# Two-layer adaptive-norm trunk: pooling mixer, causal attention, convolutional gated feed-forward

A Trainium2 kernel in Tile, and a series of changes to it. Each change is traced through the code, then its result is given.

The kernel keeps 256 tokens transposed in `xT` and runs two layers: a windowed pooling mixer in the first, causal attention with a bucketed position bias in the second, each followed by a gated feed-forward with a three-tap convolution. The weights of `steps` arrive in `raw` tiles by DMA, are split into `hi` and `lo` halves by the scalar and vector engines, and wait in `pending` until `run_half` issues their matmuls. `group_T` forms each product from three matmuls (hi by hi, hi by lo, lo by hi) that accumulate in PSUM banks. One list, `events`, fixes the code order of loads, splits, modulation work and hooks. Semaphores come from the dependencies between tiles, and each tag shares a fixed number of slots.

## The inputs

The reference program's inputs, by name, type and shape:

~~~text
x: float32 [1, 256, 2048]
c: float32 [1, 2048]
norm_g: float32 [2, 2, 2048]
w_ada: float32 [2, 2048, 12288]
b_ada: float32 [2, 12288]
pool_w: float32 [1, 4, 512, 512]
pool_scale: float32 [1, 2048]
w_qkv: float32 [1, 2048, 6144]
w_o: float32 [1, 2048, 2048]
rel_table: float32 [32, 16]
w_up: float32 [2, 2048, 11264]
conv_w: float32 [2, 3, 11264]
conv_b: float32 [2, 11264]
w_down: float32 [2, 5632, 2048]
final_g: float32 [2048]
~~~

## The kernel

This version passes the check below.

~~~python
import math
from contextlib import ExitStack
import concourse.bass as bass
import concourse.tile as tile
from concourse import mybir
from concourse.masks import make_identity
from concourse._compat import with_exitstack
F32 = mybir.dt.float32
F32R = mybir.dt.float32r
I32 = mybir.dt.int32
AF = mybir.ActivationFunctionType
ALU = mybir.AluOpType
AX = mybir.AxisListType
PSUM = bass.MemoryType.PSUM
P = 128
EPS = 1e-6
NEG = -1e30
WINDOWS = (2, 4, 8, 16)
BUCKETS = 32
MAX_DIST = 128
def bucket_starts():
    exact = BUCKETS // 2
    def bucket(n):
        if n < exact:
            return n
        big = exact + int(math.log(n / exact) / math.log(MAX_DIST / exact) * (BUCKETS - exact) + 1e-9)
        return min(big, BUCKETS - 1)
    of = [bucket(n) for n in range(4 * MAX_DIST)]
    return [next((n for n, b in enumerate(of) if b >= want), 1 << 20) for want in range(BUCKETS)]
class InOrder:
    def __init__(self, tc, engine):
        self._tc, self._engine, self.on = tc, engine, False
    def __getattr__(self, name):
        call = getattr(self._engine, name)
        def issue(*args, **kwargs):
            ins = call(*args, **kwargs)
            return self._tc.keep_in_program_order(ins) if self.on else ins
        return issue if callable(call) else call
@with_exitstack
def trunk(ctx: ExitStack, tc: tile.TileContext, x, c, norm_g, w_ada, b_ada, pool_w, pool_scale, w_qkv, w_o,
          rel_table, w_up, conv_w, conv_b, w_down, final_g, out):
    nc = tc.nc
    pe, ve, ac = (InOrder(tc, e) for e in (nc.tensor, nc.vector, nc.scalar))
    _, S, D = x.shape
    L = w_ada.shape[0]
    F = w_down.shape[1]
    KD = D // P
    KF = F // P
    H = rel_table.shape[1]
    NT = S // P
    SCALE = float(P) ** -0.5
    C = 512
    S2 = 2 * S
    Q = 32
    const = ctx.enter_context(tc.tile_pool(name="const", bufs=1))
    wp = ctx.enter_context(tc.tile_pool(name="wp", bufs=1))
    work = ctx.enter_context(tc.tile_pool(name="work", bufs=1))
    psum = ctx.enter_context(tc.tile_pool(name="psum", bufs=1, space=PSUM))
    dram = ctx.enter_context(tc.tile_pool(name="dram", bufs=1, space=bass.MemoryType.DRAM))
    PE_BLOCKS = ((2, 5, 8, 11, 14), (3, 7, 11, 15), (2, 4, 6, 9, 11, 13, 15), (2, 5, 7, 10, 13, 15), ())
    RAW, HB, LAG, T4, PRIO = 5, 4, 2, 6, 1000
    def raw_tile(name):
        return wp.tile([P, 4 * C], F32, tag="raw", name=name, bufs=RAW)
    def bank(name):
        return psum.tile([P, C], F32, tag="mm", name=name, bufs=6)
    def aux(name):
        return psum.tile([P, C], F32, tag="aux", name=name, bufs=2)
    def wt(shape, tag, bufs, name, dt=F32):
        return work.tile(shape, dt, tag=tag, bufs=bufs, name=name)
    ident = const.tile([P, P], F32, name="ident")
    make_identity(nc, ident)
    ones = const.tile([P, P], F32, name="ones")
    nc.gpsimd.memset(ones, 1.0)
    same = const.tile([P, P], F32, name="same")
    for q in range(4):
        src = ident if q == 0 else same
        ve.tensor_tensor(same[:, 0:Q], src[:, 0:Q], ident[:, q * Q:(q + 1) * Q], op=ALU.add if q else ALU.max)
    for q in range(1, 4):
        ve.tensor_copy(same[:, q * Q:(q + 1) * Q], same[:, 0:Q])
    mean_c = const.tile([P, 1], F32, name="mean_c")
    nc.gpsimd.memset(mean_c, 1.0 / D)
    eps_c = const.tile([P, 1], F32, name="eps_c")
    nc.gpsimd.memset(eps_c, EPS)
    def rows_of(ap1):
        return ap1.rearrange("(k p) -> k p", p=P)
    def load_rows(name, rows, parts, eng):
        tiles = []
        for done in range(0, rows, P):
            n = min(P, rows - done)
            r = wt([P, P], "vec", 4, f"{name}_r{done}")
            for lo, cnt, src in parts:
                a, b = max(lo, done), min(lo + cnt, done + n)
                if a < b:
                    eng.dma_start(r[a - done:b - done, :], src[a - lo:b - lo, :])
            tiles.append((done, n, r))
        return tiles
    def to_columns(name, rows, tiles):
        t = const.tile([P, rows], F32, name=name)
        for done, n, r in tiles:
            ps = aux(f"{name}_p{done}")
            pe.transpose(ps[:, :n], r[:n, :], ident[:n, :n])
            ve.tensor_copy(t[:, done:done + n], ps[:, :n])
        return t
    c_rows = load_rows("cT", KD, [(0, KD, rows_of(c[0]))], nc.sync)
    xn = []
    for t in range(NT):
        r = wt([P, D], "act", 4, f"x{t}")
        nc.sync.dma_start(r, x[0, t * P:(t + 1) * P, :])
        xn.append(r)
    cond = const.tile([P, KD], F32, name="cond")
    ac.activation(cond, to_columns("cT", KD, c_rows), AF.Silu)
    xT = const.tile([P, KD, S], F32, name="xT")
    NV = 2 * L * KD
    NB = 6 * KD
    v_parts = [(i * KD, KD, rows_of(norm_g[i // 2, i % 2])) for i in range(2 * L)]
    v_parts += [(NV, KD, rows_of(pool_scale[0])), (NV + KD, KD, rows_of(final_g))]
    v_rows = load_rows("vecs", NV + 2 * KD, v_parts, nc.scalar)
    b_rows = load_rows("bT", L * NB, [(l * NB, NB, rows_of(b_ada[l])) for l in range(L)], nc.scalar)
    def transposed(j, name):
        ps = aux(name)
        for jj in range(2):
            for t in range(NT):
                pe.transpose(ps[:, jj * S + t * P:jj * S + (t + 1) * P],
                                    xn[t][:, (j + jj) * P:(j + jj + 1) * P], ident)
        return ps
    def g_of(l, i):
        return vT[:, (2 * l + i) * KD:(2 * l + i + 1) * KD]
    def b_of(l, ch):
        return bT[:, l * NB + ch * KD:l * NB + (ch + 1) * KD]
    conv_c = {}
    def load_conv(l):
        nf = 2 * KF
        srcs = [(f"cw{l}{j}", conv_w[l, j]) for j in range(3)] + [(f"cb{l}", conv_b[l])]
        rows = [(n, load_rows(n, nf, [(0, nf, rows_of(v))], nc.gpsimd)) for n, v in srcs]
        for j, (n, r) in enumerate(rows):
            conv_c[l, j] = to_columns(n, nf, r)
    mod = const.tile([P, L, 6, KD], F32, name="mod")
    gsc = const.tile([P, L, 2, KD], F32, name="gsc")
    gate1 = const.tile([P, KD], F32, name="gate1")
    ada = {}
    def mod_done(l, ch, j0, n, sums):
        js = slice(j0, j0 + n)
        m = mod[:, l, ch, js]
        if len(sums.shape) == 2:
            ve.tensor_tensor(m, sums, b_of(l, ch)[:, js], op=ALU.add)
        else:
            for q in range(4):
                ps = slice(q * Q, (q + 1) * Q)
                ve.tensor_tensor(m[ps, :], sums[ps, :, q], b_of(l, ch)[ps, js], op=ALU.add)
        if ch in (1, 4):
            ve.scalar_tensor_tensor(gsc[:, l, ch // 3, js], m, 1.0, g_of(l, ch // 3)[:, js],
                                           op0=ALU.add, op1=ALU.mult)
        if (l, ch) == (0, 2):
            ve.tensor_tensor(gate1[:, js], m, pool_s[:, js], op=ALU.mult)
        if (l, ch) == (0, 5):
            acts["ready"] = True
            run_waiting()
    def ada_load(l, ch, k):
        def load():
            r = raw_tile(f"wa{l}_{ch}_{k}")
            nc.sync.dma_start(r, w_ada[l, k * P:(k + 1) * P, ch * D:(ch + 1) * D])
            return r
        return load
    def ada_add(l, ch, k, r):
        if (l, ch) not in ada:
            ada[l, ch] = wt([P, D], "acc", 1, f"acc{l}_{ch}")
            ve.tensor_scalar(ada[l, ch], r, cond[:, k:k + 1], None, op0=ALU.mult)
        else:
            a = ada[l, ch]
            ve.scalar_tensor_tensor(a, r, cond[:, k:k + 1], a, op0=ALU.mult, op1=ALU.add)
    def ada_side(l, ch, k):
        def use(r):
            if k == 0:
                run_folds()
            ada_add(l, ch, k, r)
            if k < KD - 1:
                return
            a = ada[l, ch]
            cols = wt([P, 4 * KD], "cols", 2, f"cols{l}_{ch}")
            def fold(i):
                t = wt([P, S], "pt", 3, f"turn{l}_{ch}_{i}")
                ve.transpose(t, a[:, i * S:(i + 1) * S])
                ve.tensor_reduce(cols[:, i * S // Q:(i + 1) * S // Q], t.rearrange("p (b c) -> p b c", c=Q), AX.X, ALU.add)
            def finish():
                ps = aux(f"modc{l}_{ch}")
                pe.matmul(ps[:, :4 * KD], same, cols, start=True, stop=True)
                mod_done(l, ch, 0, KD, ps[:, :4 * KD].rearrange("p (k q) -> p k q", q=4))
            folds.extend([lambda i=i: fold(i) for i in range(D // S)] + [lambda: defer(6, finish)])
        return use
    def slice_load(ch, s, q, pair):
        nk, w = (2, 2) if pair else (4, 1)
        def load():
            r = raw_tile(f"ws{ch}_{s}_{q}")
            rows = w_ada[0, q * nk * P:(q + 1) * nk * P, :].rearrange("(k p) d -> p k d", p=P)
            for j in range(w):
                c0 = (ch + j) * D + s * C
                nc.sync.dma_start(r.rearrange("p (k j c) -> p k j c", k=nk, j=w)[:, :, j, :], rows[:, :, c0:c0 + C])
            return r
        return load
    def slice_use(ch, s, q, pair):
        on_pe = PE_BLOCKS[ch if ch < 3 else 3 if s == 0 else 4]
        nk, w = (2, 2) if pair else (4, 1)
        def use(r):
            if q == 0:
                ada["n"] = ada.get("n", -1) + 1
                if ada["n"] == 0:
                    ada["acc"] = wt([P, D], "acc", 1, "accs")
                if on_pe:
                    ada["row"] = [bank(f"row{ch}_{s}_{j}") for j in range(w)]
            odd = ada["n"] % 2
            a, row = (ada["acc"][:, i * w * C:(i + 1) * w * C] for i in ((odd, 1 - odd) if pair else (odd, 2 + odd)))
            ps = ada.get("row")
            with tc.high_priority(offset=PRIO):
                for kk in range(nk):
                    k = nk * q + kk
                    rk = r[:, kk * w * C:(kk + 1) * w * C]
                    if k in on_pe:
                        for j in range(w):
                            pe.matmul(ps[j][0:1, :], cond[:, k:k + 1], rk[:, j * C:(j + 1) * C], start=(k == on_pe[0]),
                                      stop=(k == on_pe[-1]))
                    elif k == 0:
                        ac.activation(a, rk, AF.Copy, scale=cond[:, k:k + 1])
                    else:
                        ve.scalar_tensor_tensor(a, rk, cond[:, k:k + 1], a, op0=ALU.mult, op1=ALU.add)
            if nk * (q + 1) == KD:
                with tc.high_priority(offset=2 * PRIO):
                    if on_pe:
                        for j in range(w):
                            ac.activation(row[0:1, j * C:(j + 1) * C], ps[j][0:1, :], AF.Copy)
                    ps = ada["ps", ch, s] = aux(f"mods{ch}_{s}")
                    for j in range(4 * w):
                        pe.matmul(ps[:, j:j + 1], a[:, j * P:(j + 1) * P], ones[:, 0:1], start=(j == 0), stop=not on_pe,
                                  skip_group_check=True)
                    for j in range(4 * w if on_pe else 0):
                        pe.matmul(ps[:, j:j + 1], row[0:1, j * P:(j + 1) * P], ones[0:1, 0:1], start=False, stop=True,
                                  skip_group_check=True)
        return use
    def slice_events(ch, s, pair):
        return [(slice_load(ch, s, q, pair), slice_use(ch, s, q, pair)) for q in range(8 if pair else 4)]
    def slice_done(ch, s, pair):
        ps = ada.pop(("ps", ch, s))
        for j in range(2 if pair else 1):
            mod_done(0, ch + j, 4 * s, 4, ps[:, 4 * j:4 * j + 4])
    sq = {}
    def squares(j0, n, first, apart=False):
        s = wt([P, n, S], "t4", T4, f"sq{j0}")
        ac.activation(s[:, :n, :], xT[:, j0:j0 + n, :], AF.Square)
        if first:
            sq["a"] = wt([P, S], "sqa", 1, f"sqa{j0}")
            sq["sum"] = [sq["a"]]
            ve.tensor_copy(sq["a"], s[:, 0, :])
        if apart:
            sq["sum"] += [s[:, i, :] for i in range(n)]
            return
        a = sq["a"]
        for i in range(1 if first else 0, n):
            ve.tensor_tensor(a, a, s[:, i, :], op=ALU.add)
    def mean_tokens():
        ps = aux("ms")
        for i, a in enumerate(sq["sum"]):
            for t in range(NT):
                pe.matmul(ps[:, t:t + 1], a[:, t * P:(t + 1) * P], mean_c, start=(i + t == 0),
                          stop=(i == len(sq["sum"]) - 1), skip_group_check=True)
        return ps[:, :NT]
    def rstd_tokens(m):
        s = wt([P, NT], "st", 8, "st_s")
        ac.activation(s, m, AF.Sqrt, bias=eps_c)
        mh = wt([P, NT], "st", 8, "st_h")
        ve.tensor_scalar(mh, m, EPS, -0.5, op0=ALU.add, op1=ALU.mult)
        r = wt([P, NT], "st", 8, "st_r")
        ve.reciprocal(r, s)
        q = wt([P, NT], "st", 8, "st_q")
        for t in range(NT):
            ve.scalar_tensor_tensor(q[:, t:t + 1], r[:, t:t + 1], mh[:, t:t + 1], r[:, t:t + 1], op0=ALU.mult,
                                    op1=ALU.mult)
        r2 = wt([P, NT], "st", 8, "st_r2")
        ve.scalar_tensor_tensor(r2, q, 1.5, r, op0=ALU.add, op1=ALU.mult)
        return r2
    def root_ready():
        d = wt([P, 1], "st", 8, "st_d")
        ac.activation(d, mean_c, AF.Sqrt)
    def rstd_row(m):
        r = rstd_tokens(m)
        ps = aux("rrow")
        for t in range(NT):
            pe.matmul(ps[:, t * P:(t + 1) * P], r[:, t:t + 1].to_broadcast([P, P]), ident, start=(t == 0), stop=True,
                      skip_group_check=True)
        return ps[:, :S]
    def split(dst, j0, n, src):
        hi = dst[:, j0:j0 + n, 0:S]
        ac.activation(hi, src, AF.Copy)
        ve.tensor_tensor(dst[:, j0:j0 + n, S:S2], src, hi.bitcast(F32), op=ALU.subtract)
    hs = {}
    def new_h(name):
        hs["h"] = const.tile([P, KD, S2], F32R, name=name, tag="h")
    def scaled(dst, src, l, i, j, vec):
        a, b = gsc[:, l, i, j:j + 1], mod[:, l, 3 * i, j:j + 1]
        if vec:
            ve.tensor_scalar(dst, src, a, b, op0=ALU.mult, op1=ALU.add)
        else:
            ac.activation(dst, src, AF.Identity, bias=b, scale=a)
    def h_block(l, i, j):
        sh = mod[:, l, 3 * i, j:j + 1]
        t = wt([P, S], "pt", 3, f"ht{l}{i}_{j}")
        (ve.scalar_tensor_tensor(t, xT[:, j, :], gsc[:, l, i, j:j + 1], sq["row"], op0=ALU.mult,
                                            op1=ALU.mult))
        hi = hs["h"][:, j, 0:S]
        (ac.activation(hi, t, AF.Identity, bias=sh))
        return lambda: (ve.scalar_tensor_tensor(hs["h"][:, j, S:S2], t, sh, hi.bitcast(F32), op0=ALU.add,
                                                           op1=ALU.subtract))
    def h_blocks(l, i, j0, n):
        rest = None
        for j in range(j0, j0 + n):
            nxt = h_block(l, i, j)
            if rest:
                rest()
            rest = nxt
        rest()
    def norm_h(l, i):
        with tc.high_priority(offset=PRIO):
            sq["row"] = rstd_row(mean_tokens())
            new_h(f"h{l}_{i}")
            h_blocks(l, i, 0, 4)
        for j in range(4, KD, 2):
            ahead.extend([lambda j=j: h_blocks(l, i, j, 2)] + [None] * REST)
    steps = []
    hooks = {}
    tasks = []
    ahead = []
    deferred = []
    folds = []
    groups = [0]
    def after(i, f):
        hooks.setdefault(i, []).append(f)
    def run_folds():
        while folds:
            folds.pop(0)()
    def defer(halves, f):
        deferred.append([halves, f])
    def task(f, group=math.inf):
        tasks.append((group, f))
    def run_tasks(n=1, upto=-1):
        while tasks and (n > 0 or any(g <= upto for g, _ in tasks)):
            tasks.pop(0)[1]()
            n -= 1
    def new_group():
        groups[0] += 1
        run_tasks(0, groups[0] - 3)
        return groups[0]
    def group_T(src, nk, c0, rhs, done, name, home=None, each=None):
        box = {}
        def part(f):
            return box["a"][f // 2][:, (f % 2) * S:(f % 2 + 1) * S]
        def home_part(f):
            return home()[:, f * S:(f + 1) * S]
        def to_home(k0):
            def add(b, ps):
                o = home()[:, b * C:(b + 1) * C]
                if k0 == 0:
                    ac.activation(o, ps, AF.Copy)
                else:
                    ve.tensor_tensor(o, o, ps, op=ALU.add)
            def adds(banks=box["a"]):
                for b, ps in enumerate(banks):
                    add(b, ps)
                if k0 == nk - 4:
                    done(home_part, math.inf)
            defer(2, adds)
        def products(f, k, hi, lo):
            o = part(f)
            first = k % 4 if home else k
            for kk in range(2):
                h, w = rhs(k + kk), slice(f * P, (f + 1) * P)
                pe.matmul(o, hi[:, kk, w], h[:, 0:S], start=(first + kk == 0 and f % 2 == 0), stop=False,
                                 skip_group_check=True)
                pe.matmul(o, hi[:, kk, w], h[:, S:S2], start=False, stop=False, skip_group_check=True)
                pe.matmul(o, lo[:, kk, w], h[:, 0:S], start=False,
                                 stop=(k + kk == nk - 1 or (home is not None and first + kk == 3)),
                                 skip_group_check=True)
        def use_of(k0):
            def use(half, hi, lo):
                if half == 0 and (k0 == 0 or home):
                    box["g"] = math.inf if home else new_group()
                    box["a"] = [bank(f"{name}_{b}") for b in range(2)]
                if k0 < nk - 4 and not home:
                    for f in range(4):
                        products(f, k0 + 2 * half, hi, lo)
                elif half == 0:
                    box["h"] = (hi, lo)
                else:
                    for f in range(4):
                        products(f, k0, *box["h"])
                        products(f, k0 + 2, hi, lo)
                        if each and f % 2:
                            each(part, f - 1)
                    if home:
                        to_home(k0)
                    elif done:
                        done(part, box["g"])
            return use
        return [(src, k, c0, use_of(k)) for k in range(0, nk, 4)]
    acts = {}
    waiting = []
    def run_waiting():
        while waiting:
            task(waiting.pop(0))
    def conv_task(o, part, group, f, l, j, then=None):
        def go():
            u = part(f)
            ac.activation(o[:, f, :], u, AF.Identity, bias=conv_c[l, 3][:, j:j + 1],
                                 scale=conv_c[l, 2][:, j:j + 1])
            for back in (1, 2):
                ve.scalar_tensor_tensor(o[:, f, back:S], u[:, 0:S - back], conv_c[l, 2 - back][:, j:j + 1],
                                               o[:, f, back:S], op0=ALU.mult, op1=ALU.add)
            if then:
                then()
        task(go, group)
    def residual(part, f, g, j):
        ve.scalar_tensor_tensor(xT[:, j, :], part(f), g[:, j:j + 1], xT[:, j, :], op0=ALU.mult, op1=ALU.add)
    def updated(part, g, og, f):
        j = og * 4 + f
        def go():
            for i in range(2):
                residual(part, f + i, g, j + i)
                if j == KD - 2:
                    squares(j + i, 1, False, True)
        def go2():
            squares(j, 2, j == 0, j == KD - 4)
        if j >= KD - 4:
            go()
            if j < KD - 2:
                go2()
        else:
            defer(2, go)
            defer(3, go2)
    def h_of(k):
        return hs["h"][:, k, :]
    NG = KF // 4
    PARTS = ((0, 4), (4, 8), (8, NG))
    HOMES, FIRST, LEAD = 10, 11, 3
    REST, MIX, PRE, SPARE = 1, 2, 2, 2
    QUIET, LATE, START = 7, -0.2, 61
    def ffn(l):
        led = 0
        for pi, (ga, gb) in enumerate(PARTS):
            ups, held = [], []
            start, led = ga + led, LEAD if l == pi == 0 else 0
            for gi in range(start, gb + led):
                box = {}
                def home(i, gi=gi, box=box):
                    if gi >= 4:
                        if i not in box:
                            box[i] = wt([P, 4 * S], "t4", T4, f"home{gi}_{i}")
                        return box[i]
                    if "home" not in box:
                        box["home"] = wt([P, 8 * S], "act", 4, f"home{gi}")
                    return box["home"][:, i * 4 * S:(i + 1) * 4 * S]
                def val_done(part, group, gi=gi, box=box):
                    box["v"] = wt([P, 4, S], "t4", T4, f"val{l}_{gi}")
                    for f in range(4):
                        conv_task(box["v"], part, group, f, l, gi * 4 + f)
                def gate_done(part, group, gi=gi, box=box, last=gb, held=held):
                    o = wt([P, 4, S], "t4", T4, f"gate{l}_{gi}")
                    def finish():
                        def go():
                            ac.activation(o, o, AF.Silu)
                            m = box["v"]
                            ve.tensor_tensor(m, o, m, op=ALU.mult)
                        def go2():
                            a = wt([P, 4, S2], "act", 4, f"act{l}_{gi}", F32R)
                            split(a, 0, 4, box["v"])
                            acts[l, gi] = a
                        task(go)
                        if gi < last:
                            task(go2)
                        else:
                            held.append(go2)
                    for f in range(4):
                        conv_task(o, part, group, f, l, KF + gi * 4 + f, finish if f == 3 else None)
                early = l == pi == 0 and len(ups) < HOMES
                homes = [(lambda i=i, home=home: home(i)) if early and len(ups) + i < HOMES else None for i in range(2)]
                ups.append(group_T(w_up[l], KD, gi * C, h_of, val_done, f"uv{l}_{gi}", homes[0]))
                ups.append(group_T(w_up[l], KD, F + gi * C, h_of, gate_done, f"ug{l}_{gi}", homes[1]))
            if pi == 0:
                n = FIRST if l == 0 else 3
                rows = [list(r) for r in zip(*ups[:n])]
                ups = ups[n:]
                if l == 0 and MIX:
                    more = [p for u in ups[:MIX] for p in u]
                    ups = ups[MIX:]
                    odd = HOMES % 2
                    last = rows[-1][HOMES - odd:]
                    for r in rows[-1][:HOMES - odd]:
                        last += [r] + more[:1]
                        more = more[1:]
                    rows[-1] = last + more
                for r in rows:
                    steps.extend(r)
            for u in ups:
                steps.extend(u)
            last = pi == len(PARTS) - 1
            downs = []
            for og in range(D // C):
                def down_done(part, group, og=og, last=last, pi=pi):
                    if last:
                        if l == L - 1:
                            final_block(og)
                    elif l == 0 and pi == 0:
                        y = wt([P, 4, S], "t4", T4, f"dy{og}")
                        for f in range(4):
                            task(lambda f=f: ac.activation(y[:, f, :], part(f), AF.Copy), group)
                        waiting.append(lambda: [residual(lambda f: y[:, f, :], f, mod[:, l, 5, :], og * 4 + f)
                                                for f in range(4)])
                        if "ready" in acts:
                            run_waiting()
                    else:
                        for f in range(4):
                            task(lambda f=f: residual(part, f, mod[:, l, 5, :], og * 4 + f), group)
                def down_each(part, f, og=og):
                    updated(part, mod[:, l, 5, :], og, f)
                    if l == L - 1 and og == D // C - 1:
                        final_scaled(og, f, 2)
                def rhs(k, ga=ga):
                    while (l, ga + k // 4) not in acts:
                        run_tasks()
                    return acts[l, ga + k // 4][:, k % 4, :]
                downs.append(group_T(w_down[l, ga * C:gb * C, :], 4 * (gb - ga), og * C, rhs, down_done,
                                     f"d{l}_{pi}_{og}", None, down_each if last else None))
            for same in zip(*downs[:3]):
                steps.extend(same)
            steps.extend(downs[3])
            after(len(steps) - 1, lambda held=held: [task(f) for f in held])
            if last:
                after(len(steps) - 5, root_ready)
                after(len(steps) - 1, (lambda: norm_h(l + 1, 0)) if l < L - 1 else final_store)
    bias_dram = dram.tile([H, S + P], F32, name="bias_dram")
    def bias_rows():
        starts = bucket_starts() + [1 << 20]
        st = const.tile([P, BUCKETS + 1], F32, name="starts")
        for b, v in enumerate(starts):
            nc.gpsimd.memset(st[:, b:b + 1], float(v))
        rel = const.tile([BUCKETS, H + 8], F32, name="rel")[:, :H]
        nc.gpsimd.dma_start(rel, rel_table)
        e = wt([H, S + P], "t4", T4, "bias_e")
        nc.gpsimd.memset(e, NEG)
        for t in range(NT):
            ni = wt([P, 1], "st", 8, f"ni{t}", I32)
            nc.gpsimd.iota(ni, pattern=[[0, 1]], base=t * P, channel_multiplier=1)
            n = wt([P, 1], "st", 8, f"nf{t}")
            ve.tensor_copy(n, ni)
            ge = wt([P, BUCKETS + 1], "oh", 2, f"ge{t}")
            ve.tensor_scalar(ge, st, n, None, op0=ALU.is_le)
            oh = wt([P, BUCKETS + 1], "oh", 2, f"oh{t}")
            ve.tensor_tensor(oh[:, :BUCKETS], ge[:, :BUCKETS], ge[:, 1:], op=ALU.subtract)
            ps = aux(f"ohp{t}")
            pe.transpose(ps[:BUCKETS, :P], oh[:, :BUCKETS], ident)
            ohT = wt([BUCKETS, P], "vec", 4, f"ohT{t}")
            ve.tensor_copy(ohT, ps[:BUCKETS, :P])
            ps2 = aux(f"ohe{t}")
            pe.matmul(ps2[:H, :P], rel, ohT, start=True, stop=True)
            ve.tensor_copy(e[:, P - 1 + t * P:P - 1 + (t + 1) * P], ps2[:H, :P])
        nc.gpsimd.dma_start(bias_dram, e)
    def bias_tile(hg):
        b = wt([P, 4, S], "t4", T4, f"bias{hg}")
        W = S + P
        nc.gpsimd.dma_start(b, bass.AP(tensor=bias_dram.tensor, offset=bias_dram.offset + hg * 4 * W,
                                     ap=[[1, P], [W, 4], [1, S]]))
        return b
    att = {}
    o_all = {}
    def qk_done(which, hg):
        def done(part, group):
            o = wt([P, 4, S], "t4", T4, f"{which}{hg}")
            for f in range(4):
                ac.activation(o[:, f, :], part(f), AF.Copy, scale=SCALE if which == "q" else 1.0)
            att[which, hg] = o
        return done
    def v_group(hg):
        box = {}
        def use_of(k0):
            def use(half, hi, lo):
                if k0 == 0 and half == 0:
                    new_group()
                    box["a"] = [bank(f"v{hg}_{t}") for t in range(NT)]
                k = k0 + 2 * half
                for t in range(NT):
                    for kk in range(2):
                        h = h_of(k + kk)
                        a = h[:, t * P:(t + 1) * P]
                        r = h[:, S + t * P:S + (t + 1) * P]
                        ps = box["a"][t]
                        pe.matmul(ps, a, lo[:, kk, :], start=(k + kk == 0), stop=False)
                        pe.matmul(ps, a, hi[:, kk, :], start=False, stop=False)
                        pe.matmul(ps, r, hi[:, kk, :], start=False, stop=(k + kk == KD - 1))
                if k == KD - 2:
                    v = wt([P, NT, C], "t4", T4, f"vs{hg}")
                    for t in range(NT):
                        ac.activation(v[:, t, :], box["a"][t], AF.Copy)
                    att["v", hg] = v
            return use
        return [(w_qkv[0], k, 2 * D + hg * C, use_of(k)) for k in range(0, KD, 4)]
    def scores(hg, t):
        q, k = att["q", hg], att["k", hg]
        n = (t + 1) * P
        if t == 0:
            att["b", hg] = bias_tile(hg)
        b = att["b", hg]
        sm = wt([P, 4, n], "t4", T4, f"sm{t}_{hg}")
        per = C // n
        for h0 in range(0, 4, per):
            ps = aux(f"sc{hg}_{t}_{h0}")
            for h in range(h0, h0 + per):
                pe.matmul(ps[:, (h - h0) * n:(h - h0 + 1) * n], q[:, h, t * P:(t + 1) * P], k[:, h, 0:n],
                                 start=True, stop=True)
            bb = b[:, h0:h0 + per, 0:S]
            br = bb[:, :, n - 1::-1]
            ve.tensor_tensor(sm[:, h0:h0 + per, :], ps.rearrange("p (h s) -> p h s", h=per), br, op=ALU.add)
        mx = wt([P, 4], "mx", 4, f"mx{t}_{hg}")
        ve.tensor_reduce(mx, sm, AX.X, ALU.max, negate=True)
        su = wt([P, 4], "mx", 4, f"su{t}_{hg}")
        att["p", hg, t] = sm
        def exps():
            for h in range(4):
                ac.activation(sm[:, h, :], sm[:, h, :], AF.Exp, bias=mx[:, h:h + 1], accum_out=su[:, h:h + 1])
        def shares():
            ri = wt([P, 4], "mx", 4, f"ri{t}_{hg}")
            ve.reciprocal(ri, su)
            for h in range(4):
                ve.tensor_scalar(sm[:, h, :], sm[:, h, :], ri[:, h:h + 1], None, op0=ALU.mult)
        defer(2, exps)
        defer(3, shares)
    def heads_out(hg, h0):
        v = att["v", hg]
        pts = []
        for h in range(h0, h0 + 2):
            ps = aux(f"pt{hg}_{h}")
            pe.transpose(ps[:, 0:P], att["p", hg, 0][:, h, :], ident)
            for t in range(NT):
                pe.transpose(ps[:, (1 + t) * P:(2 + t) * P], att["p", hg, 1][:, h, t * P:(t + 1) * P], ident)
            pt = wt([P, 3 * P], "pt", 3, f"pts{hg}_{h}")
            ac.activation(pt, ps[:, 0:3 * P], AF.Copy)
            pts.append(pt)
        if h0 == 0:
            o_all[hg] = wt([P, 4, S2], "act", 4, f"o{hg}", F32R)
        def values():
            po = bank(f"po{hg}_{h0}")
            for i, pt in enumerate(pts):
                h = h0 + i
                o = po[:, i * S:(i + 1) * S]
                pe.matmul(o, v[:, 0, h * P:(h + 1) * P], pt[:, 0:S], start=True, stop=False)
                pe.matmul(o[:, P:S], v[:, 1, h * P:(h + 1) * P], pt[:, S:S + P], start=False, stop=True)
            defer(1, lambda: split(o_all[hg], h0, 2, po.rearrange("p (h s) -> p h s", h=2)))
        defer(2, values)
    def attention(l):
        for hg in range(H // 4):
            qkv = [group_T(w_qkv[0], KD, D + hg * C, h_of, qk_done("k", hg), f"k{hg}"),
                   group_T(w_qkv[0], KD, hg * C, h_of, qk_done("q", hg), f"q{hg}"), v_group(hg)]
            if hg == 0:
                for same in zip(*qkv):
                    steps.extend(same)
                i = len(steps)
            else:
                steps.extend(qkv[0] + qkv[1])
                i = len(steps)
                steps.extend(qkv[2])
            after(i, lambda hg=hg: scores(hg, 0))
            after(i + 1, lambda hg=hg: scores(hg, 1))
            after(i + 4, lambda hg=hg: heads_out(hg, 0))
            after(i + 5, lambda hg=hg: heads_out(hg, 2))
        for og in range(D // C):
            def each(part, f, og=og):
                updated(part, mod[:, l, 2, :], og, f)
            if og == D // C - 1:
                after(len(steps) - 1, root_ready)
            steps.extend(group_T(w_o[0], KD, og * C, lambda k: o_all[k // 4][:, k % 4, :], None, f"wo{og}",
                                 None, each))
        after(len(steps) - 1, lambda: norm_h(l, 1))
    PAD = 16
    GB = KD // len(WINDOWS)
    pool = {}
    def pool_start():
        ti = wt([P, S], "t4", T4, "ti", I32)
        nc.gpsimd.iota(ti, pattern=[[1, S]], base=1, channel_multiplier=0)
        tf = wt([P, S], "t4", T4, "tf")
        ve.tensor_copy(tf, ti)
        inv = wt([P, len(WINDOWS), S], "t4", T4, "inv")
        for g, w in enumerate(WINDOWS):
            ve.tensor_scalar(inv[:, g, :], tf, float(w), None, op0=ALU.min)
            ve.reciprocal(inv[:, g, :], inv[:, g, :])
        pool["inv"] = inv
        pool["room"] = const.tile([P, KD * S2], F32, name="pool_room", tag="h")
        pool["turn"] = 0
    def padded():
        at = KD * S + (pool["turn"] % 3) * GB * (PAD + S)
        pool["turn"] += 1
        return pool["room"][:, at:at + GB * (PAD + S)].rearrange("p (k s) -> p k s", k=GB)
    def pool_h(g):
        h = pool["h"] = padded()
        nc.gpsimd.memset(h[:, :, 0:PAD], 0.0)
        for k2 in range(0, GB, 2):
            ps = transposed(g * GB + k2, f"xh{g}_{k2}")
            for k in range(2):
                scaled(h[:, k2 + k, PAD:], ps[:, k * S:(k + 1) * S], 0, 0, g * GB + k2 + k, False)
    def pool_sums(g):
        w, cur = WINDOWS[g], pool["h"]
        free, sh = None, 1
        while sh < w:
            nxt = padded() if sh < 4 else free
            lo = 2 * sh - 1
            ve.tensor_tensor(nxt[:, :, lo:], cur[:, :, lo:], cur[:, :, lo - sh:PAD + S - sh], op=ALU.add)
            free, cur = cur, nxt
            sh *= 2
        pool["sum"] = cur
    def pool_d(g):
        return pool["room"][:, g * GB * S:(g + 1) * GB * S].rearrange("p (k s) -> p k s", k=GB)
    def pool_less(g):
        d = pool_d(g)
        ve.tensor_tensor(d, pool["sum"][:, :, PAD:], pool["inv"][:, g:g + 1, :].to_broadcast([P, GB, S]),
                                op=ALU.mult)
        ve.tensor_tensor(d, d, pool["h"][:, :, PAD:], op=ALU.subtract)
        pool["y", g] = [bank(f"pp{g}_{b}") for b in range(2)]
    def pool_product(g, f):
        d, w = pool_d(g), pool["w"][g]
        o = pool["y", g][f // 2][:, f % 2 * S:(f % 2 + 1) * S]
        for k in range(GB):
            pe.matmul(o, w[:, k, f * P:(f + 1) * P], d[:, k, :], start=(k == 0), stop=(k == GB - 1),
                      skip_group_check=True)
    def pool_out(g):
        for f in range(GB):
            j = g * GB + f
            y = pool["y", g][f // 2][:, f % 2 * S:(f % 2 + 1) * S]
            ve.scalar_tensor_tensor(xT[:, j, :], y, gate1[:, j:j + 1], xT[:, j, :], op0=ALU.mult, op1=ALU.add)
    fin = {}
    def final_scaled(og, f, n):
        if f == 0:
            fin["y", og] = wt([P, 4, S], "t4", T4, f"fy{og}")
        for k in range(f, f + n):
            j = og * 4 + k
            ve.tensor_scalar(fin["y", og][:, k, :], xT[:, j, :], final_c[:, j:j + 1], None, op0=ALU.mult)
    def final_turned(og, t, ps):
        for k in range(4):
            pe.transpose(ps[:, k * P:(k + 1) * P], fin["y", og][:, k, t * P:(t + 1) * P], ident)
        return ps
    def final_block(og):
        if og == 0:
            fin["o"] = [wt([P, D], "act", 4, "out0"), wt([P, D], "acc", 1, "out1")]
        if og == D // C - 1:
            return
        def turn():
            for t in range(NT):
                ac.activation(fin["o"][t][:, og * C:(og + 1) * C], final_turned(og, t, aux(f"fp{og}_{t}")), AF.Copy)
        defer(3, lambda: final_scaled(og, 0, 4))
        defer(5, turn)
    def final_store():
        m = mean_tokens()
        ps = [final_turned(D // C - 1, t, bank(f"fp3_{t}")) for t in range(NT)]
        r = rstd_tokens(m)
        c = D - C
        for t in range(NT):
            o, a = fin["o"][t], r[:, t:t + 1]
            if t == 0:
                ve.tensor_scalar(o[:, :D // 2], o[:, :D // 2], a, None, op0=ALU.mult)
                nc.sync.dma_start(out[0, t * P:(t + 1) * P, :D // 2], o[:, :D // 2])
                ve.tensor_scalar(o[:, D // 2:c], o[:, D // 2:c], a, None, op0=ALU.mult)
                ve.tensor_scalar(o[:, c:], ps[t], a, None, op0=ALU.mult)
                nc.sync.dma_start(out[0, t * P:(t + 1) * P, D // 2:], o[:, D // 2:])
            else:
                ac.activation(o[:, :D // 2], o[:, :D // 2], AF.Copy, scale=a)
                nc.scalar.dma_start(out[0, t * P:(t + 1) * P, :D // 2], o[:, :D // 2])
                ac.activation(o[:, D // 2:c], o[:, D // 2:c], AF.Copy, scale=a)
                ve.tensor_scalar(o[:, c:], ps[t], a, None, op0=ALU.mult)
                nc.sync.dma_start(out[0, t * P:(t + 1) * P, D // 2:], o[:, D // 2:])
    ends = []
    for l in range(L):
        if l:
            attention(l)
            ends.append(len(steps))
        ffn(l)
        ends.append(len(steps))
    def w_load(i):
        def load():
            src, k0, c0, _ = steps[i]
            r = raw_tile(f"w{i}")
            nc.sync.dma_start(r.rearrange("p (k c) -> p k c", k=4),
                              src[k0 * P:(k0 + 4) * P, c0:c0 + C].rearrange("(k p) c -> p k c", p=P))
            return r
        return load
    pending = []
    def run_half():
        i, half, hi, lo = pending.pop(0)
        steps[i][3](half, hi, lo)
        if half == 1:
            for f in hooks.get(i, ()):
                f()
        h_next = ahead.pop(0) if ahead else None
        if h_next:
            h_next()
        else:
            run_tasks(2 if len(tasks) > MANY else 1)
        for _ in range(2):
            if folds:
                folds.pop(0)()
        for d in list(deferred):
            d[0] -= 1
            if d[0] <= 0:
                deferred.remove(d)
                d[1]()
    def w_use(i):
        def use(r):
            for half in range(2):
                hi, lo = (wp.tile([P, 2 * C + 32], F32R, tag=w, name=f"{w}{i}_{half}", bufs=HB)[:, 16:16 + 2 * C]
                          for w in ("hi", "lo"))
                src = r[:, half * 2 * C:(half + 1) * 2 * C]
                ac.activation(hi, src, AF.Copy)
                ve.tensor_tensor(lo, src, hi.bitcast(F32), op=ALU.subtract)
                pending.append((i, half) + tuple(t.rearrange("p (k c) -> p k c", k=2) for t in (hi, lo)))
                if len(pending) > LAG:
                    run_half()
        return use
    events = []
    def event(load, use):
        events.append((load, use))
    def pool_load(g):
        def load():
            r = wt([P, 4 * C], "act", 4, f"pw{g}").rearrange("p (k c) -> p k c", k=4)
            nc.sync.dma_start(r, pool_w[0, g].rearrange("(k p) c -> p k c", p=P))
            pool["w"][g] = r
        return load
    def at(i, f):
        later.setdefault(i, []).append(f)
    later = {}
    for s in range(4)[::-1]:
        e0 = len(events)
        for n, e in enumerate(e for ch in (1, 0, 2) for e in slice_events(ch, s, False)):
            event(*e)
            if n == 5:
                event(pool_load(s), lambda r: None)
        e1 = len(events)
        at(e0 + 5, lambda s=s: slice_done(1, s, False))
        at(e0 + 9, lambda s=s: slice_done(0, s, False))
        at(e0 + 9, lambda s=s: pool_h(s))
        at(e0 + 10, lambda s=s: pool_sums(s))
        at(e0 + 10, lambda s=s: pool_less(s))
        for f in range(GB):
            at(e0 + 10 + f, lambda s=s, f=f: pool_product(s, f))
        at(e1 + 1, lambda s=s: slice_done(2, s, False))
        at(e1 + 1, lambda s=s: pool_out(s))
        at(e1 + 2, lambda s=s: squares(s * GB, GB, s == 3))
        at(e0 + 1, {3: pool_start, 2: lambda: load_conv(0), 1: lambda: load_conv(1), 0: bias_rows}[s])
    def x1():
        row = rstd_row(mean_tokens())
        sq["row"] = wt([P, S], "pt", 3, "rrow")
        ac.activation(sq["row"], row, AF.Copy)
        new_h("h0_1")
    at(e1 + 3, x1)
    slices = [slice_events(4, 0, False) + slice_events(3, 0, False)] + [slice_events(3, s, True) for s in range(1, 4)]
    for e in slices[0]:
        event(*e)
    at(len(events) - 3, lambda: slice_done(4, 0, False))
    i = 0
    for s in range(4):
        nxt = slices[s + 1] if s < 3 else []
        for g in range(FIRST):
            event(w_load(i), w_use(i))
            i += 1
            if g == 0:
                at(len(events) - 1, lambda s=s: (slice_done(3, s, s > 0), h_blocks(0, 1, 4 * s, 4)))
            while nxt and (FIRST - SPARE) * (8 - len(nxt)) < 8 * (g + 1):
                event(*nxt.pop(0))
    rates = {w_up.tensor.name: 0.65, w_down.tensor.name: 0.9, w_qkv.tensor.name: 0.75, w_o.tensor.name: 0.75}
    due = 0.0
    side = [(l, ch, k) for l, ch in [(0, 5)] + [(1, ch) for ch in (1, 0, 2, 4, 3, 5)] for k in range(KD)]
    while i < len(steps):
        event(w_load(i), w_use(i))
        i += 1
        if side:
            due = min(due + rates[steps[i - 1][0].tensor.name] + (LATE if side[0][:2] == (1, 5) else 0), 2.0)
        quiet = any(-PRE <= i - e < QUIET for e in ends) or i < START
        while side and due >= 1.0 and not quiet:
            due -= 1.0
            p = side.pop(0)
            event(ada_load(*p), ada_side(*p))
    ms0 = wt([P, NT], "st", 8, "ms0")
    for t in range(NT):
        dump = wp.tile([P, 4 * C], F32, tag="raw", name=f"sqx{t}", bufs=RAW)
        ac.activation(dump, xn[t], AF.Square, accum_out=ms0[:, t:t + 1])
    m0 = wt([P, NT], "st", 8, "m0")
    ve.tensor_scalar(m0, ms0, 1.0 / D, None, op0=ALU.mult)
    r0 = rstd_tokens(m0)
    for j in range(0, KD, 2):
        ps = transposed(j, f"xps{j}")
        ac.activation(xT[:, j:j + 2, :], ps.rearrange("p (k s) -> p k s", k=2), AF.Copy)
    for t in range(NT):
        ac.activation(xn[t], xn[t], AF.Copy, scale=r0[:, t:t + 1])
    vT = to_columns("vecs", NV + 2 * KD, v_rows)
    bT = to_columns("bT", L * NB, b_rows)
    pool_s = vT[:, NV:NV + KD]
    final_c = vT[:, NV + KD:NV + 2 * KD]
    pool["w"] = {}
    tiles = []
    nl = 0
    FAST, MANY = 40, 14
    PE_ON, VE_ON, AC_ON = (), (59, 60, 61), (55, 59, 60, 61)
    first_main = 200
    for j, (load, use) in enumerate(events):
        while nl < min(len(events), j + RAW):
            tiles.append(events[nl][0]())
            nl += 1
        pe.on, ve.on, ac.on = (j >= first_main or j in o for o in (PE_ON, VE_ON, AC_ON))
        use(tiles[j])
        with tc.high_priority(offset=2 * PRIO if j >= FAST else 0):
            for f in later.get(j, ()):
                f()
    while pending:
        run_half()
_INS = ["x", "c", "norm_g", "w_ada", "b_ada", "pool_w", "pool_scale", "w_qkv", "w_o", "rel_table", "w_up", "conv_w",
        "conv_b", "w_down", "final_g"]
_OUTS = [((1, 256, 2048), "float32")]
def kernel(**inputs):
    import numpy as _np
    import concourse.bacc as _bacc
    import concourse.tile as _tile
    from concourse import mybir as _mybir
    from concourse.bass_utils import run_bass_kernel_spmd as _run
    nc = _bacc.Bacc("TRN2", target_bir_lowering=False, num_devices=1)
    arrays, args = {}, []
    for name in _INS:
        a = _np.ascontiguousarray(inputs[name])
        arrays[f"in_{name}_dram"] = a
        args.append(nc.dram_tensor(f"in_{name}_dram", a.shape, _mybir.dt.from_np(a.dtype), kind="ExternalInput").ap())
    for i, (shape, dtype) in enumerate(_OUTS):
        dt = _mybir.dt.from_np(_np.dtype(dtype))
        args.append(nc.dram_tensor(f"out_{i}_dram", shape, dt, kind="ExternalOutput").ap())
    with _tile.TileContext(nc, schedule_with_timeline_sim=True) as tc:
        trunk(tc, *args)
    r = _run(nc, [arrays], core_ids=[0])
    got = tuple(r.results[0][f"out_{i}_dram"] for i in range(len(_OUTS)))
    return got[0]
~~~

## The check

Each version is built for the chip and then run in the instruction-level simulator with its race detector on. The run must end, and the outputs must be finite and agree with the reference within bounds. A version can fail by a data race (a PSUM bank conflict among them), a semaphore race, a deadlock, NaN or inf, wrong values, a read of memory that it has not written, or a refusal by the build. The simulator fills memory that was never written with NaN and refuses most reads of bytes that still belong to an earlier tile. Tile gives a tile its slot at its first write; tiles of one tag take their slots in the order in which the code first writes them, while other ready work may be reordered; a deadlock over slots is found when the kernel is built.

## Change 1, to the kernel above

~~~diff
--- before.py
+++ after.py
@@ -58,7 +58,7 @@
     psum = ctx.enter_context(tc.tile_pool(name="psum", bufs=1, space=PSUM))
     dram = ctx.enter_context(tc.tile_pool(name="dram", bufs=1, space=bass.MemoryType.DRAM))
     PE_BLOCKS = ((2, 5, 8, 11, 14), (3, 7, 11, 15), (2, 4, 6, 9, 11, 13, 15), (2, 5, 7, 10, 13, 15), ())
-    RAW, HB, LAG, T4, PRIO = 5, 4, 2, 6, 1000
+    RAW, HB, LAG, T4, PRIO = 5, 5, 3, 6, 1000
     def raw_tile(name):
         return wp.tile([P, 4 * C], F32, tag="raw", name=name, bufs=RAW)
     def bank(name):
@@ -808,8 +808,8 @@
     def w_use(i):
         def use(r):
             for half in range(2):
-                hi, lo = (wp.tile([P, 2 * C + 32], F32R, tag=w, name=f"{w}{i}_{half}", bufs=HB)[:, 16:16 + 2 * C]
-                          for w in ("hi", "lo"))
+                hi = wp.tile([P, 2 * C], F32R, tag="hi", name=f"hi{i}_{half}", bufs=HB)
+                lo = wp.tile([P, 2 * C], F32R, tag="lo", name=f"lo{i}_{half}", bufs=HB)
                 src = r[:, half * 2 * C:(half + 1) * 2 * C]
                 ac.activation(hi, src, AF.Copy)
                 ve.tensor_tensor(lo, src, hi.bitcast(F32), op=ALU.subtract)
~~~

The change raises HB from 4 to 5 and LAG from 2 to 3, and allocates hi and lo as whole tiles of 2 * C columns without the 16-column margins. Two things are to be checked: whether five hi and five lo slots fit in an SBUF partition beside every other tile, and whether the halves held in pending never need more slots than HB gives.

In `wp`, `raw` takes 5 slots of 8192 bytes a partition and `hi` and `lo` take 10 of 4096: 81920. In `work`, `act` takes 32768, `t4` 24576, `acc` 8192, `pt` 4608, and the rest, rounded to 32 bytes a slot, bring it to 74432. In `const`, `h` takes 32768, `xT` 16384 and small tiles 4224, plus eight convolution tiles of 2 * KF columns. The groups of the last `PARTS` entry share 4 `act` slots, so KF is at most 48 and those eight take at most 3072. The sum, 212800, is under the about 208 KiB that the Trainium skill (SBUF — State Buffer) leaves usable. No instruction touched the margins.

Number the halves in write order. Half n takes the slot of half n-5. By then `if len(pending) > LAG:` has run half n-4. If n-5 was kept by `box["h"] = (hi, lo)`, half n-4 is its step's second half and issues both sets of products. Every reader of the slot precedes the write, so no write waits on later work.

Verdict: it passes the check.

Result: the version passed the check.

## Change 2, on top of change 1

~~~diff
--- before.py
+++ after.py
@@ -58,7 +58,7 @@
     psum = ctx.enter_context(tc.tile_pool(name="psum", bufs=1, space=PSUM))
     dram = ctx.enter_context(tc.tile_pool(name="dram", bufs=1, space=bass.MemoryType.DRAM))
     PE_BLOCKS = ((2, 5, 8, 11, 14), (3, 7, 11, 15), (2, 4, 6, 9, 11, 13, 15), (2, 5, 7, 10, 13, 15), ())
-    RAW, HB, LAG, T4, PRIO = 5, 5, 3, 6, 1000
+    RAW, HB, LAG, T4, PRIO = 5, 4, 2, 6, 1000
     def raw_tile(name):
         return wp.tile([P, 4 * C], F32, tag="raw", name=name, bufs=RAW)
     def bank(name):
@@ -371,10 +371,10 @@
             first = k % 4 if home else k
             for kk in range(2):
                 h, w = rhs(k + kk), slice(f * P, (f + 1) * P)
-                pe.matmul(o, hi[:, kk, w], h[:, 0:S], start=(first + kk == 0 and f % 2 == 0), stop=False,
+                pe.matmul(o, lo[:, kk, w], h[:, 0:S], start=(first + kk == 0 and f % 2 == 0), stop=False,
                                  skip_group_check=True)
-                pe.matmul(o, hi[:, kk, w], h[:, S:S2], start=False, stop=False, skip_group_check=True)
-                pe.matmul(o, lo[:, kk, w], h[:, 0:S], start=False,
+                pe.matmul(o.rearrange("p (a s) -> p a s", a=1).to_broadcast([P, 2, S]), hi[:, kk, w],
+                                 h.rearrange("p (a s) -> p a s", a=2), start=False,
                                  stop=(k + kk == nk - 1 or (home is not None and first + kk == 3)),
                                  skip_group_check=True)
         def use_of(k0):
~~~

The change returns HB to 4 and LAG to 2, issues the lo product first in products, and merges both hi products into one matmul whose output view repeats o. Two things are to be checked: whether each element of o accumulates both products when one matmul names it twice, and whether start=True on the lo product opens each bank correctly for both values of f % 2.

`o` is `part(f)`, 256 of a bank's 512 columns. `to_broadcast([P, 2, S])` puts a dimension of count 2 and step 0 before those 256 columns, while `h.rearrange("p (a s) -> p a s", a=2)` streams 512 moving columns. Columns s and 256 + s of one matmul therefore both go to element s. The Trainium skill (PSUM — Partial Sum Buffer) lets one matmul add onto what an earlier one left, but a wait can stand only between instructions, never between two writes of one. An output that names elements twice is no valid output, and the build refuses it as the call is traced. Step 0 has a home: its half 0 issues no matmul and sets `box["h"] = (hi, lo)`, and its half 1 reaches `products(f, k0, *box["h"])`. The lo matmul is accepted there; the broadcast one is not.

The start flag is sound. For f = 0 and 2 the lo product clears the bits of its whole bank; f = 1 and 3 find theirs clear in columns 256 to 511 and overwrite. The build stops at the second matmul of `products`.

Verdict: the build refuses it.

Result: the version was refused by the build.

~~~text
AssertionError: Matmult output 0 (uv0_0_0_1107): the access pattern [[512, 128], [0, 2], [1, 256]] ([step, count] pairs, steps in elements) names some elements more than once. No semaphore wait can go between two writes of one instruction, and bass does not define which of them stays (an accumulating DMA loses additions). Name each element once, or split the instruction into several, each waiting for the one before to complete.
  line 791, in run_half: steps[i][3](half, hi, lo)
  line 392, in use: products(f, k0, *box["h"])
  line 376, in products: pe.matmul(o.rearrange("p (a s) -> p a s", a=1).to_broadcast([P, 2, S]), hi[:, kk, w],
  line 36, in issue: ins = call(*args, **kwargs)
~~~

## Change 3, to the kernel above

~~~diff
--- before.py
+++ after.py
@@ -58,7 +58,7 @@
     psum = ctx.enter_context(tc.tile_pool(name="psum", bufs=1, space=PSUM))
     dram = ctx.enter_context(tc.tile_pool(name="dram", bufs=1, space=bass.MemoryType.DRAM))
     PE_BLOCKS = ((2, 5, 8, 11, 14), (3, 7, 11, 15), (2, 4, 6, 9, 11, 13, 15), (2, 5, 7, 10, 13, 15), ())
-    RAW, HB, LAG, T4, PRIO = 5, 4, 2, 6, 1000
+    RAW, HB, LAG, T4, PRIO = 5, 5, 3, 6, 1000
     def raw_tile(name):
         return wp.tile([P, 4 * C], F32, tag="raw", name=name, bufs=RAW)
     def bank(name):
@@ -371,10 +371,10 @@
             first = k % 4 if home else k
             for kk in range(2):
                 h, w = rhs(k + kk), slice(f * P, (f + 1) * P)
-                pe.matmul(o, hi[:, kk, w], h[:, 0:S], start=(first + kk == 0 and f % 2 == 0), stop=False,
+                pe.matmul(o, lo[:, kk, w], h[:, 0:S], start=(first + kk == 0 and f % 2 == 0), stop=False,
                                  skip_group_check=True)
-                pe.matmul(o, hi[:, kk, w], h[:, S:S2], start=False, stop=False, skip_group_check=True)
-                pe.matmul(o, lo[:, kk, w], h[:, 0:S], start=False,
+                pe.matmul(o.rearrange("p (a s) -> p a s", a=1).to_broadcast([P, 2, S]), hi[:, kk, w],
+                                 h.rearrange("p (a s) -> p a s", a=2), start=False,
                                  stop=(k + kk == nk - 1 or (home is not None and first + kk == 3)),
                                  skip_group_check=True)
         def use_of(k0):
~~~

The change raises HB to 5 and LAG to 3 with the padded hi and lo tiles, and has products issue lo first, then one hi matmul over a repeated view of o. Two things are to be checked: whether each element of o accumulates both products of that matmul, and whether ten padded hi and lo slots fit in an SBUF partition beside the other tiles.

`o` covers 256 columns of one bank. The view `to_broadcast([P, 2, S])` repeats it with step 0 and count 2, and the moving operand streams the two 256-column parts of `h` in one instruction. Each element of `o` is thus the target of two writes of the same matmul, for which no wait or defined order exists. Such an output pattern is refused when the call is traced. Step 0 keeps half 0 in `box["h"]`; on its half 1, `products(f, k0, *box["h"])` issues the lo matmul and then meets the refusal at the hi one.

The ten padded slots take 4224 bytes each, so `wp` needs 40960 + 42240 = 83200. `work` needs 74432. `const` needs 53376 plus eight convolution tiles; the third entry of `PARTS`, (8, NG), must hold a group, so KF is at least 36 and those tiles take at least 2304. The sum is at least 213312, over the about 212,800 usable bytes. That is a second fault, but slot sizes are maxima over all tiles of a tag and are settled when the pools close, after the body. The matmul is met first.

Verdict: the build refuses it.

Result: the version was refused by the build.

~~~text
AssertionError: Matmult output 0 (uv0_0_0_1111): the access pattern [[512, 128], [0, 2], [1, 256]] ([step, count] pairs, steps in elements) names some elements more than once. No semaphore wait can go between two writes of one instruction, and bass does not define which of them stays (an accumulating DMA loses additions). Name each element once, or split the instruction into several, each waiting for the one before to complete.
  line 791, in run_half: steps[i][3](half, hi, lo)
  line 392, in use: products(f, k0, *box["h"])
  line 376, in products: pe.matmul(o.rearrange("p (a s) -> p a s", a=1).to_broadcast([P, 2, S]), hi[:, kk, w],
  line 36, in issue: ins = call(*args, **kwargs)
~~~

## Change 4, to the kernel above

~~~diff
--- before.py
+++ after.py
@@ -58,7 +58,7 @@
     psum = ctx.enter_context(tc.tile_pool(name="psum", bufs=1, space=PSUM))
     dram = ctx.enter_context(tc.tile_pool(name="dram", bufs=1, space=bass.MemoryType.DRAM))
     PE_BLOCKS = ((2, 5, 8, 11, 14), (3, 7, 11, 15), (2, 4, 6, 9, 11, 13, 15), (2, 5, 7, 10, 13, 15), ())
-    RAW, HB, LAG, T4, PRIO = 5, 4, 2, 6, 1000
+    RAW, HB, LAG, T4, PRIO = 5, 5, 3, 6, 1000
     def raw_tile(name):
         return wp.tile([P, 4 * C], F32, tag="raw", name=name, bufs=RAW)
     def bank(name):
~~~

The change raises HB from 4 to 5 and LAG from 2 to 3, leaving the padded hi and lo tiles as they are. Two things are to be checked: whether the halves held in pending always leave a hi and a lo slot for the next write, and whether five slots of 2 * C + 32 columns per tag fit in an SBUF partition beside all other tiles.

Half n, counted in write order, takes the slot of half n-5, and `if len(pending) > LAG:` has by then run half n-4. A half 0 kept by `box["h"] = (hi, lo)` is read for the last time when its step's half 1 runs, which is n-4 if the kept one is n-5. Three pending halves, one kept and one being written make five, so HB covers them and no slot wait closes a circle.

Each padded tile has 2 * C + 32 = 1056 columns, 4224 bytes a partition. Ten of them are 42240, and with 5 `raw` slots of 8192 `wp` needs 83200. `const` has `h` (32768), `xT` (16384), small tiles (4224) and eight convolution tiles of 2 * KF columns; (8, NG) in `PARTS` must hold a group, so KF is at least 36 and these add at least 2304, making at least 55680. The Trainium skill (SBUF — State Buffer) leaves about 208 KiB, so at most about 74,000 bytes remain for `work`. Its tags `act`, `t4`, `acc`, `pt`, `vec`, `sqa`, `cols` and the small ones need 74432. The pool cannot be placed.

Verdict: the build refuses it.

Result: the version was refused by the build.

~~~text
ValueError: Not enough space for pool "work" with 72.6875 kb per partition, max_allocated=0 in MemoryType.SB. There was 71.71875 kb per partition left
  Pool allocated at kernel.py:57
  line 935, in kernel: trunk(tc, *args)
~~~
